# A change to a kernel

A Trainium2 kernel in raw Bass. Each change is traced through the code before it is run; then its result is given, and at the end why.

## The inputs

From the reference program:

~~~python
D_MODEL = 1024
BATCH = 1
SEQ = 256
DEPTH = 2
PLE_DIM = 256
EPS = 1e-6
N_ATTN_HEADS = 8
N_BUCKETS = 32
MAX_DISTANCE = 128
SC_WIDTH = D_MODEL // 2
CONV_WIDTH = 3
SWA_HEADS = N_ATTN_HEADS
SWA_KV_HEADS = 2
SWA_HEAD_DIM = (D_MODEL // 2) // SWA_HEADS
SWA_WINDOW = 128
SWA_BLOCK = 128
SWA_Q_WIDTH = SWA_HEADS * SWA_HEAD_DIM
SWA_KV_WIDTH = SWA_KV_HEADS * SWA_HEAD_DIM
D_IN_EVEN = 3 * SC_WIDTH + SWA_Q_WIDTH + 2 * SWA_KV_WIDTH
MOBA_HEADS = N_ATTN_HEADS
MOBA_HEAD_DIM = D_MODEL // MOBA_HEADS
MOBA_BLOCK = 256
MOBA_TOPK = 3
MOBA_Q_CHUNK = 32
D_FF = ((8 * D_MODEL // 3 + 127) // 128) * 128
N_EXPERTS = 8
TOP_K = 2
D_FF_EXPERT = 7 * D_MODEL // 2
N_EVEN = (DEPTH + 1) // 2
N_ODD = DEPTH // 2
kernel_name = "hybrid_conv_swa_moba_moe_trunk"
_drawn_inputs = setup_inputs
def setup_inputs(seed: int = 0) -> dict:
    key = jax.random.key(seed)
    ks = iter(jax.random.split(key, 40))
    f32 = jnp.float32
    def dense(shape, fan_in):
        return jax.random.normal(next(ks), shape, f32) * (fan_in ** -0.5)
    def gain(shape):
        return 1.0 + 0.05 * jax.random.normal(next(ks), shape, f32)
    return {
        "x": jax.random.normal(next(ks), (BATCH, SEQ, D_MODEL), f32),
        "p": jax.random.normal(next(ks), (DEPTH, BATCH, SEQ, PLE_DIM), f32),
        "rel_bias": 0.5 * jax.random.normal(next(ks), (N_BUCKETS, N_ATTN_HEADS), f32),
        "final_norm": gain((D_MODEL,)),
        "e_norm_mix": gain((N_EVEN, D_MODEL)),
        "e_w_in": dense((N_EVEN, D_MODEL, D_IN_EVEN), D_MODEL),
        "e_conv_w": dense((N_EVEN, CONV_WIDTH, SC_WIDTH), CONV_WIDTH),
        "e_sinks": 0.5 * jax.random.normal(next(ks), (N_EVEN, SWA_HEADS), f32),
        "e_w_out": dense((N_EVEN, SC_WIDTH + SWA_Q_WIDTH, D_MODEL), SC_WIDTH + SWA_Q_WIDTH),
        "e_norm_ffn": gain((N_EVEN, D_MODEL)),
        "e_ffn_gate": dense((N_EVEN, D_MODEL, D_FF), D_MODEL),
        "e_ffn_up": dense((N_EVEN, D_MODEL, D_FF), D_MODEL),
        "e_ffn_down": dense((N_EVEN, D_FF, D_MODEL), D_FF),
        "e_norm_ple": gain((N_EVEN, D_MODEL)),
        "e_ple_gate": dense((N_EVEN, D_MODEL, D_MODEL), D_MODEL),
        "e_ple_proj": dense((N_EVEN, PLE_DIM, D_MODEL), PLE_DIM),
        "o_norm_mix": gain((N_ODD, D_MODEL)),
        "o_w_qkv": dense((N_ODD, D_MODEL, 3 * D_MODEL), D_MODEL),
        "o_w_o": dense((N_ODD, D_MODEL, D_MODEL), D_MODEL),
        "o_norm_ffn": gain((N_ODD, D_MODEL)),
        "o_router": dense((N_ODD, D_MODEL, N_EXPERTS), D_MODEL),
        "o_exp_gate": dense((N_ODD, N_EXPERTS, D_MODEL, D_FF_EXPERT), D_MODEL),
        "o_exp_up": dense((N_ODD, N_EXPERTS, D_MODEL, D_FF_EXPERT), D_MODEL),
        "o_exp_down": dense((N_ODD, N_EXPERTS, D_FF_EXPERT, D_MODEL), D_FF_EXPERT),
        "o_norm_ple": gain((N_ODD, D_MODEL)),
        "o_ple_gate": dense((N_ODD, D_MODEL, D_MODEL), D_MODEL),
        "o_ple_proj": dense((N_ODD, PLE_DIM, D_MODEL), PLE_DIM),
    }
def setup_inputs(seed=0):
    import zlib
    import numpy as np
    out = dict(_drawn_inputs(seed))
    spreads = {}
    factors = {'e_sinks': 4.742, 'o_norm_ple': 66.872, 'e_norm_ple': 3.262, 'o_norm_mix': 2.96}
    for name, (base, spread) in spreads.items():
        noise = np.random.default_rng([zlib.crc32(name.encode()), seed]).standard_normal(out[name].shape)
        drawn = base * np.exp(spread * noise) if base else spread * noise
        out[name] = jnp.asarray(drawn.astype(out[name].dtype))
    for name, factor in factors.items():
        out[name] = (out[name] * factor).astype(out[name].dtype)
    return out
~~~

## The kernel

This version passes the check below. Parts that the changes do not touch are left out, as marked.

~~~python
from contextlib import ExitStack
import numpy as np
import concourse.bass as bass
from concourse import mybir
F32 = mybir.dt.float32
F32R = mybir.dt.float32r
I32 = mybir.dt.int32
U32 = mybir.dt.uint32
ALU = mybir.AluOpType
ACT = mybir.ActivationFunctionType
AX = mybir.AxisListType.X
P = 128
SEQ, D, HEADS, BUCKETS, PLE = 256, 1024, 8, 32, 256
TT = SEQ // P
KC = D // P
EPS = 1e-6
HALF = 512
MASKED = -1e30
DIAGS = 3 * P
SC = D // 2
SWA_D, SWA_KV, SWA_WINDOW = 64, 2, 128
MOBA_D = D // HEADS
D_FF = 2816
PAIRS = D_FF // (2 * P)
EXPERTS, TOP_K, D_FFE = 8, 2, 3584
BLOCKS = D_FFE // HALF
EXTRA = 3
JOBS = EXPERTS + EXTRA
TILE = 2048
RAW, SPLIT = 6, 3
Q0_T, KV_T, CONV_T = 0, 2, 3
OUT0_T = 9
FFN_T = 13
PLE0_T = FFN_T + 3 * PAIRS
QKV_T = PLE0_T + 5
OUT1_T = QKV_T + 3 * HEADS // 2
PROJ1_T = OUT1_T + 4
# ... lines 38 to 41 left out
C_IDENT, C_TRI, C_IOTA, C_ONES = 0, P, 2 * P, 3 * P
# ... lines 43 to 59 left out
    for layer, reach in ((0, SWA_WINDOW), (1, SEQ)):
# ... lines 61 to 65 left out
def trunk(nc, x, p, rel_bias, final_norm, e_norm_mix, e_w_in, e_conv_w, e_sinks, e_w_out,
# ... lines 67 to 69 left out
    gains = [e_norm_mix[0:1], e_norm_ffn[0:1], e_norm_ple[0:1], o_norm_mix[0:1], o_norm_ffn[0:1],
             o_norm_ple[0:1], final_norm.rearrange("(a d) -> a d", a=1)]
# ... lines 72 to 74 left out
    with ExitStack() as ctx:
        def sb(name, shape, dt=F32):
            return ctx.enter_context(nc.sbuf_tensor(name, shape, dt))
        def sem(name):
            return ctx.enter_context(nc.semaphore(name))
# ... lines 80 to 83 left out
        xn = sb("xn", [P, TT, D])
        x_hi = sb("x_hi", [P, KC, SEQ], F32R)
        x_lo = sb("x_lo", [P, KC, SEQ], F32R)
        m_hi = sb("m_hi", [P, KC, SEQ], F32R)
        m_lo = sb("m_lo", [P, KC, SEQ], F32R)
        p_hi = sb("p_hi", [P, 2, 2, SEQ], F32R)
        p_lo = sb("p_lo", [P, 2, 2, SEQ], F32R)
        r_raw = sb("r_raw", [P, KC, EXPERTS])
        r_hi = sb("r_hi", [P, KC, EXPERTS], F32R)
        r_lo = sb("r_lo", [P, KC, EXPERTS], F32R)
# ... lines 94 to 99 stand in the diff
        bias = sb("bias", [P, HEADS, DIAGS])
        sink = sb("sink", [P, HEADS])
        conv_w = sb("conv_w", [P, 3 * SC // P])
        ssq = sb("ssq", [P, 4, TT])
        rstd = sb("rstd", [P, TT])
# ... lines 105 to 107 left out
        diag = probT[0:HEADS].rearrange("p b n -> p (b n)")
# ... lines 109 to 114 stand in the diff
        taps = work[0:3 * SC // P, 4992:5120]
# ... lines 116 to 123 left out
        q1T = work[:, 0:2 * D].rearrange("p (j t) -> p j t", j=HEADS)
        k1T = work[:, 2 * D:4 * D].rearrange("p (j t) -> p j t", j=HEADS)
# ... lines 126 to 134 left out
        pick = work[:, 3 * D:3 * D + 2 * P].rearrange("p (t s) -> p t s", t=TT)
        pick_g = work[:, 3 * D + 2 * P:3 * D + 4 * P].rearrange("p (t s) -> p t s", t=TT)
# ... lines 137 to 145 left out
        jobs = sb("jobs", [P, JOBS + 1, 2, TT])
        job = sb("job", [P, 1, 2, TT])
        job_int = sb("job_int", [1, EXTRA + 2], I32)
# ... lines 149 to 152 left out
        iota = cst[:, C_IOTA:C_IOTA + P]
        E = EXPERTS
        R = lambda a, n: route[:, a:a + n]
        logit = R(0, 16).rearrange("p (t e) -> p t e", t=TT)
        top, negtop = R(16, 2), R(24, 2)
        ex = R(32, 16).rearrange("p (t e) -> p t e", t=TT)
        rank = R(48, 16).rearrange("p (t e) -> p t e", t=TT)
        chosen = R(64, 16).rearrange("p (t e) -> p t e", t=TT)
        gate = R(80, 16).rearrange("p (t e) -> p t e", t=TT)
        pos1 = R(96, 16).rearrange("p (t e) -> p t e", t=TT)
        den, rden = R(112, 2), R(114, 2)
        over, orank, eid = R(116, 8), R(124, 8), R(144, EXTRA + 2)
        is_o = R(320, EXTRA * E).rearrange("p (o e) -> p o e", o=EXTRA)
# ... lines 166 to 173 stand in the diff
        home = R(688, 16).rearrange("p (t e) -> p t e", t=TT)
        mine = R(704, 32).rearrange("p (k t e) -> p k t e", k=TOP_K, t=TT)
        picked = R(736, 32).rearrange("p (k t e) -> p k t e", k=TOP_K, t=TT)
        gated = R(768, 32).rearrange("p (k t e) -> p k t e", k=TOP_K, t=TT)
        shift, rows = R(800, 8), R(808, 4).rearrange("p (k t) -> p k t", k=TOP_K)
        over_pairs = R(816, 64).rearrange("p (e f) -> p e f", e=E)
        over_sum = R(880, 8)
        bank = [ctx.enter_context(nc.psum_tensor(f"bank{i}", [P, HALF], F32)) for i in range(8)]
        tile_loaded = [sem(f"tile_loaded{i}") for i in range(RAW)]
# ... lines 183 to 189 stand in the diff
        scaled_made = sem("scaled_made")
# ... lines 191 to 197 left out
        h_ready, squares_made, xn_ready = sem("h_ready"), sem("squares_made"), sem("xn_ready")
        xT_ready, x_hi_made, x_lo_made = sem("xT_ready"), sem("x_hi_made"), sem("x_lo_made")
# ... lines 200 to 206 stand in the diff
        silu_made, hid_made = sem("silu_made"), sem("hid_made")
        hid_hi_made, hid_lo_made = sem("hid_hi_made"), sem("hid_lo_made")
        gated_made = sem("gated_made")
        sig_made, proj_made = sem("sig_made"), sem("proj_made")
# ... lines 211 to 213 left out
        pick_made, gather_ready, xg_hi_made, xg_lo_made = sem("pick_made"), sem("gather_ready"), sem("xg_hi_made"), sem("xg_lo_made")
        job_read = sem("job_read")
# ... lines 216 to 221 left out
        ranked, pool_step, count_ready, xg_free = sem("ranked"), sem("pool_step"), sem("count_ready"), sem("xg_free")
        xg_scattered, xg_loaded = sem("xg_scattered"), sem("xg_loaded")
# ... lines 224 to 229 stand in the diff
            return eng.value_load(job_int[0:1, EXTRA + 1:EXTRA + 2], min_val=EXPERTS - 1, max_val=JOBS - 1)
        def at(k, j=None, b=None):
# ... lines 232 to 249 left out
        QUARTERS = [(half, t) for half in range(2) for t in range(TT)]
# ... lines 251 to 255 left out
        def _(sp):
# ... lines 257 to 328 left out
            sp.wait_ge(jobs_ready, 1)
            e = expert_of(last)
            blocks(e, last)
            rest(e, last, 6 * BLOCKS - 2)
# ... lines 333 to 341 stand in the diff
        def _(pool):
# ... lines 343 to 361 left out
            def link(ins):
                ins.then_inc(pool_step, 1)
                steps[0] += 1
                pool.wait_ge(pool_step, steps[0])
# ... lines 366 to 391 left out
            def find_rows():
# ... lines 393 to 405 left out
                for k in range(TOP_K):
                    sum_experts((gated[:, k], gate_of[:, k].unsqueeze(2)), (picked[:, k], rows[:, k].unsqueeze(2)))
# ... lines 408 to 418 stand in the diff
                                                xn[:, t], None).then_inc(xg_scattered, 16)
# ... lines 420 to 429 left out
                for k in range(TOP_K):
                    for t in range(TT):
# ... lines 432 to 444 stand in the diff
# ... lines 445 to 448 left out
            def split(n, slot=None, rounds=None):
                slot = n % RAW if slot is None else slot
                rounds = n // RAW if rounds is None else rounds
                act.wait_ge(tile_loaded[slot], 16 * rounds + 16)
                act.activation(w_hi[:, slot % SPLIT], raw[:, slot], ACT.Copy).then_inc(hi_made, 1)
            def load_table(use, function):
                act.activation(table_probe[:, use:use + 1], cst[0:1, 0:1], function)
            def step(n, slot=None, rounds=None):
                act.wait_ge(tile_used, n + 1)
                split(n + SPLIT if slot is None else None, None if slot is None else (slot + SPLIT) % RAW, rounds)
            def square(i, q):
# ... lines 460 to 466 stand in the diff
                    act.wait_ge(xT_ready, 4 * i + g + 1)
                    for k in range(2 * g, 2 * g + 2):
                        act.activation(x_hi[:, k, :], bank[TURN_BANKS[i][g]][:, (k % 2) * SEQ:(k % 2 + 1) * SEQ], ACT.Copy,
                                       scale=gainT[:, k, i:i + 1]).then_inc(x_hi_made, 1)
# ... lines 471 to 495 left out
            def attention(layer, lead, extra):
                first = layer * HEADS
                def exponentials(hd):
                    a = first + hd
                    s, st = score[:, a % 2], stat[:, a % 2]
                    act.wait_ge(negmax_ready, a + 1)
                    act.activation(s[:, 0:P], s[:, 0:P], ACT.Exp, bias=st[:, 1, 0:1], accum_out=st[:, 2, 0:1])
                    if layer == 0:
                        act.activation(st[:, 3, :], st[:, 1, :], ACT.Exp, bias=sink[:, hd:hd + 1])
                    act.activation(s[:, P:DIAGS], s[:, P:DIAGS], ACT.Exp, bias=st[:, 1, 1:2],
                                   accum_out=st[:, 2, 1:2]).then_inc(exp_made, 1)
                def output(hd):
# ... lines 508 to 516 stand in the diff
                        output(hd - 1)
                    act.wait_ge(probT_ready, first + hd + 1)
                    if hd == 0:
                        act.wait_ge(diag_stored, 16)
                    act.activation(probT[:, hd % 2], bank[6][:, 0:DIAGS], ACT.Copy).then_inc(probT_made, 1)
                    if hd + 2 < HEADS:
                        exponentials(hd + 2)
                output(HEADS - 1)
# ... lines 525 to 600 left out
            def qkv_tile(i):
                act.wait_ge(tile_used, QKV_T + i + 1)
                if i == 2:
# ... lines 604 to 609 stand in the diff
                                       scale=rstd[:, t:t + 1]).then_inc(v1_made, 1)
# ... lines 611 to 620 left out
            step(OUT1_T + 2)
# ... lines 622 to 644 stand in the diff
# ... lines 645 to 655 left out
            def block(b, j=None, y=False):
# ... lines 657 to 664 left out
                if y:
                    act.wait_ge(y_made, 2 * j + 2)
                    act.dma_start(y_dram[bass.ds(j * P, P), :], y_sb).then_inc(y_stored, 16)
# ... lines 668 to 670 left out
# ... lines 671 to 678 stand in the diff
# ... lines 679 to 700 left out
            norm(5, lambda: step(n - 1, (GATE1_T - 1) % RAW, (GATE1_T - 1 + SPLIT) // RAW + (JOB_TILES // RAW) * nj))
# ... lines 702 to 707 stand in the diff
            def three(dst, stat_hl, mov_hl, start, stop, tick=None):
                for i, (a, b) in enumerate(PASSES):
                    mm = pe.matmul(dst, stat_hl[a], mov_hl[b], start=start and i == 0, stop=stop and i == 2)
                if tick is not None:
                    mm.then_inc(tick, 1)
            def w_tile(slot, n):
                return [w[:, slot % SPLIT].rearrange("p (c n) -> p c n", n=n) for w in (w_hi, w_lo)]
            def both(pair, *at):
                return [t[at] for t in pair]
            XHL, MHL = (x_hi, x_lo), (m_hi, m_lo)
            ALL = slice(None)
            def wait_tile(n):
                pe.wait_ge(lo_made, n + 1)
# ... lines 721 to 753 left out
            def down_tile(n, a, c0, b0, start, stop, slot=None, last=False, norm=None, chunks=(0, 1), before=None):
                wait_tile(n)
                w = w_tile(n if slot is None else slot, D)
                for pos, b in enumerate(BANKS):
                    t, half = b // 2, b % 2
                    if before is not None and pos in before:
                        before[pos]()
                    if norm is not None and pos == 0:
                        wait_chunks(norm, 1)
                    for kk in chunks:
                        three(bank[b0 + b][:, :], both(a, ALL, c0 + kk, slice(t * P, (t + 1) * P)),
                              both(w, ALL, kk, slice(half * HALF, (half + 1) * HALF)),
                              start and kk == 0, stop and kk == 1,
                              None if kk == 0 else tile_used if b == 3 else sum_ready if last else None)
            def turn_x(i, half):
                for g in range(2 * half, 2 * half + 2):
                    pe.wait_ge(*((h_ready, 4 * (i - 1) + 2 * half + 2) if i else (xn_ready, 2 * half + 2)))
                    for k in range(2 * g, 2 * g + 2):
                        for t in range(TT):
                            at = k % 2 * SEQ + t * P
                            mm = pe.transpose(bank[TURN_BANKS[i][g]][:, at:at + P], (h if i else xn)[:, t, k * P:(k + 1) * P], ident)
                    mm.then_inc(xT_ready, 1)
# ... lines 776 to 779 left out
            def attention(layer, qT_of, kT_of, v_of, lead, extra, out_tile):
                def scores(hd):
                    a = layer * HEADS + hd
                    b = bank[4 + a % 2]
# ... lines 784 to 790 stand in the diff
                def output(hd):
                    a = layer * HEADS + hd
                    if layer == 1:
                        pe.wait_ge(v1_made, 2 * (hd // 2) + 2)
# ... lines 795 to 799 left out
# ... lines 800 to 808 stand in the diff
# ... lines 809 to 893 left out
            def acc_down(n, a, slot, last):
                wait_tile(n)
# ... lines 896 to 903 stand in the diff
                                           w[m][:, kk, half * HALF:(half + 1) * HALF], start=False,
                                           stop=last and (kk, i) == (1, 2), skip_group_check=True)
                    if b == 3:
                        mm.then_inc(tile_used, 1)
# ... lines 908 to 920 left out
            def gate(i, n, at, before=None):
                for g in range(4):
                    if i == 2 and g == 0:
                        wait_chunks(i, KC - 1)
                    down_tile(n + g, XHL, 2 * g, 4, g == 0, g == 3, at + g, last=g == 3, norm=i if g == 0 else None,
# ... lines 926 to 938 stand in the diff
                else:
                    wait_tile(QKV_T + i)
# ... lines 941 to 947 stand in the diff
                          before={3: lambda: turn_x(4, 0)} if (i, chunks) == (3, (1,)) else None)
# ... lines 949 to 966 left out
            for t in range(TT):
# ... lines 968 to 975 stand in the diff
# ... lines 976 to 978 left out
# ... lines 979 to 986 stand in the diff
                                       pick[:, t], start=t == 0, stop=t == TT - 1)
# ... lines 988 to 1008 left out
            def gate_up(k, j=None, b=None, rows=None, hid=None):
                for i in range(4):
                    if i == 2 and hid is not None:
# ... lines 1012 to 1018 stand in the diff
                              (i % 2, kk) == (0, 0), (i % 2, kk) == (1, 3), tile_used if kk == 3 else None)
# ... lines 1020 to 1035 left out
            def blocks(j):
# ... lines 1037 to 1039 left out
                with pe.Fori(2, BLOCKS - 1) as b:
# ... lines 1041 to 1050 stand in the diff
            with pe.Fori(0, last) as j:
# ... lines 1052 to 1054 left out
                gate_up(end - 2, j, rows=j + 1, hid=BLOCKS * j + BLOCKS)
# ... lines 1056 to 1062 stand in the diff
            down(end - 4, last, None, BLOCKS * last + (BLOCKS - 1), parts=(0,))
# ... lines 1064 to 1070 left out
        def _(ve):
            steps = [0]
            def link(ins):
                ins.then_inc(vec_step, 1)
                steps[0] += 1
                ve.wait_ge(vec_step, steps[0])
            def split(n, slot=None):
                slot = n % RAW if slot is None else slot % RAW
# ... lines 1079 to 1092 stand in the diff
                ve.wait_ge(rstd_made, i + 1)
            def rstd_diag():
                for t in range(TT):
                    ve.tensor_scalar(rdiag[:, t * P:(t + 1) * P], ident, rstd[:, t:t + 1], None, ALU.mult).then_inc(rdiag_made, 1)
            def lows(i, halves=(0, 1)):
                for k in [4 * half + c for half in halves for c in range(4)]:
                    ve.wait_ge(x_hi_made, KC * i + k // 2 * 2 + 2)
                    src = bank[TURN_BANKS[i][k // 2]][:, (k % 2) * SEQ:(k % 2 + 1) * SEQ]
                    ve.scalar_tensor_tensor(out=x_lo[:, k, :], in0=src, scalar=gainT[:, k, i:i + 1], in1=x_hi[:, k, :],
# ... lines 1102 to 1113 stand in the diff
                    at, src = h[:, t, half * HALF:(half + 1) * HALF], bank[first + 2 * t + half][:, :]
# ... lines 1115 to 1119 left out
            def attention(layer, scale, lead, extra):
                first = layer * HEADS
                def maxima(hd):
                    a = first + hd
                    s, st = score[:, a % 2], stat[:, a % 2]
# ... lines 1125 to 1132 stand in the diff
                        ve.tensor_scalar(st[:, 1, :], st[:, 0, :], sink[:, hd:hd + 1], -1.0, ALU.max, ALU.mult)\
                            .then_inc(negmax_ready, 1)
                    else:
                        ve.tensor_scalar(st[:, 1, :], st[:, 0, :], -1.0, None, ALU.mult).then_inc(negmax_ready, 1)
                def output(hd):
# ... lines 1138 to 1146 stand in the diff
                    ve.wait_ge(exp_made, a + 1)
# ... lines 1148 to 1274 left out
            lows(3)
# ... lines 1276 to 1349 stand in the diff
                    at = h[:, t, half * HALF:(half + 1) * HALF]
                    ve.tensor_tensor(at, at, bank[4 + 2 * t + half][:, :], ALU.add).then_inc(h_ready, 1)
# ... lines 1352 to 1366 left out
            def block(b, j=None):
# ... lines 1368 to 1372 left out
# ... lines 1373 to 1383 stand in the diff
# ... lines 1384 to 1386 left out
            with ve.Fori(0, last) as j:
# ... lines 1388 to 1390 left out
# ... lines 1391 to 1397 stand in the diff
# ... lines 1398 to 1427 left out
~~~

## The check

Each version is built for the chip and then run in the instruction-level simulator with its race detector on. The run must end, and the outputs must be finite and agree with the reference within bounds. A version can fail by a data race, a semaphore race, a deadlock, NaN or inf, wrong values, a read of memory that it has not written, or a refusal by the build. The simulator fills memory that was never written with NaN and refuses most reads of bytes that still belong to an earlier tile. The race detector takes semaphore waits and drains, with what follows from them, as order. Queue order serves between TensorE's matmuls and transposes, except in the row-tile case below; on another engine it does not order a compute instruction's write after an earlier compute instruction's read, whatever the distance. It also counts as data races, when nothing orders them, two engines on one PSUM bank and 32-partition quadrant, reads included; two matmuls from different row tiles of one tiling mode into one bank and quadrant; and two Pool instructions in which different Q7 cores both read or both write the same 16 partitions, the cores being counted from each operand's start partition. A wait on an engine's compute instruction covers its earlier compute instructions. Most reads of SBUF or PSUM bytes last written under another tensor's name are refused, padding included.

## Change 1, to the kernel above

~~~diff
--- before.py
+++ after.py
@@ -94,6 +94,7 @@
         zeros_r = sb("zeros_r", [P, P], F32R)
         gain = sb("gain", [P, D])
         gainT = sb("gainT", [P, KC, 6])
+        q_scale = sb("q_scale", [P, TT])
         rrow = sb("rrow", [P, SEQ])
         cst = sb("cst", [P, C_END])
         rel = sb("rel", [BUCKETS + 1, HEADS])
@@ -109,6 +110,7 @@
         work = sb("work", [P, 6 * D])
         gain_rows = work[0:6, 0:D]
         rdiag = score[:, 0, 0:SEQ]
+        hg = work[:, 4 * D:6 * D].rearrange("p (t n) -> p t n", t=TT)
         gated_up = work[:, 2 * HALF:3 * HALF]
         proj1 = bias[:, 0:6].rearrange("p h m -> p (h m)")[:, 0:2 * D].rearrange("p (b n) -> p b n", b=4)
         oh = work[0:BUCKETS + 1, 4224:4992]
@@ -166,8 +168,8 @@
         eid_terms = R(352, EXTRA * E).rearrange("p (o e) -> p o e", o=EXTRA)
         terms = R(384, 4 * EXTRA * E).rearrange("p (q t o e) -> p q t o e", q=2, t=TT, o=EXTRA)
         sums = R(512, 4 * EXTRA).rearrange("p (q t o) -> p q t o", q=2, t=TT)
-        tmp = R(160, 64).rearrange("p (e f) -> p e f", e=E)
-        tmp2 = R(224, 64).rearrange("p (e f) -> p e f", e=E)
+        tmp = R(160, 128).rearrange("p (t e f) -> p t e f", t=TT, e=E)
+        tmp2 = R(888, 128).rearrange("p (t e f) -> p t e f", t=TT, e=E)
         before = cst[:, C_BEFORE:C_EIDX].rearrange("p (e f) -> p e f", e=E)
         eidx = cst[:, C_EIDX:C_END]
         spill = R(672, 16).rearrange("p (t e) -> p t e", t=TT)
@@ -183,7 +185,7 @@
         hi_made, lo_made, tile_used = sem("hi_made"), sem("lo_made"), sem("tile_used")
         x_loaded, cst_loaded = [sem("x_loaded0"), sem("x_loaded1")], sem("cst_loaded")
         diag_in_loaded, aux_loaded = sem("diag_in_loaded"), sem("aux_loaded")
-        gain_rows_loaded, last_gain_loaded = sem("gain_rows_loaded"), sem("last_gain_loaded")
+        gain_rows_loaded, gain_loaded = sem("gain_rows_loaded"), sem("gain_loaded")
         gainT_ready, gainT_made = sem("gainT_ready"), sem("gainT_made")
         rstd_made, rdiag_made = sem("rstd_made"), sem("rdiag_made")
         rrow_ready, rrow_made, rows_scaled = sem("rrow_ready"), sem("rrow_made"), sem("rows_scaled")
@@ -200,7 +202,7 @@
         vec_step = sem("vec_step")
         q0_made, kv0_made, c_made, b_made = sem("q0_made"), sem("kv0_made"), sem("c_made"), sem("b_made")
         conv_hi_made, conv_lo_made, conv_made = sem("conv_hi_made"), sem("conv_lo_made"), sem("conv_made")
-        qk1_made, v1_made = sem("qk1_made"), sem("v1_made")
+        q1_made, k1_made, v1_made = sem("q1_made"), sem("k1_made"), sem("v1_made")
         scores_ready, negmax_ready, exp_made = sem("scores_ready"), sem("negmax_ready"), sem("exp_made")
         probs_ready, probT_ready, probT_made = sem("probs_ready"), sem("probT_ready"), sem("probT_made")
         oT_ready, oT_hi_made, oT_lo_made = sem("oT_ready"), sem("oT_hi_made"), sem("oT_lo_made")
@@ -224,6 +226,8 @@
         y_stored, y_rows_stored, y_gathered = sem("y_stored"), sem("y_rows_stored"), sem("y_gathered")
         out_stored = sem("out_stored")
         sum_ready = sem("sum_ready")
+        h_weighted, early_out, late_out = sem("h_weighted"), sem("early_out"), sem("late_out")
+        gates_made, proj_ready = sem("gates_made"), sem("proj_ready")
         block = ctx.enter_context(nc.Block())
         def last_job(eng):
             eng.wait_ge(count_ready, 1)
@@ -333,9 +337,9 @@
             nj = last + 1
             for i in range(4):
                 load(JOB_TILES * nj + (GATE1_T + i), rows_of(o_ple_gate[0], i), slot=(GATE1_T + i) % RAW)
-            for q in range(4):
-                t, cols = q // 2, slice(q % 2 * HALF, (q % 2 + 1) * HALF)
-                sp.wait_ge(xn_ready, 4 + q + 1)
+            for q in (2, 0, 3, 1):
+                (half, t), cols = QUARTERS[q], slice(q // 2 * HALF, (q // 2 + 1) * HALF)
+                sp.wait_ge(late_out if half else early_out, t + 1)
                 sp.dma_start(out[0, t * P:(t + 1) * P, cols], xn[:, t, cols]).then_inc(out_stored, 16)
             sp.wait_ge(out_stored, 16 * 4)
         @block.gpsimd
@@ -408,11 +412,10 @@
                 pool.tensor_scalar(row_of[:, :, :], rows, -1.0, None, ALU.add).then_inc(rows_made, 1)
             def route_rows():
                 pool.wait_ge(xg_zeroed, 16)
-                pool.wait_ge(ranked, 2)
+                pool.wait_ge(ranked, 1 + TT)
                 rank_experts()
                 find_rows()
                 pool.wait_ge(rows_made, 1)
-                pool.wait_ge(rows_scaled, 2)
                 for k in range(TOP_K):
                     for t in range(TT):
                         pool.indirect_dma_start(xg_dram, bass.IndirectOffsetOnAxis(ap=row_of[:, k, t:t + 1], axis=0),
@@ -432,13 +435,28 @@
                         pool.indirect_dma_start(y_of[k][t], None, y_dram,
                                                 bass.IndirectOffsetOnAxis(ap=row_of[:, k, t:t + 1], axis=0))\
                             .then_inc(y_gathered, 16)
-            pool.dma_start(gain[:, :], bass.AP(tensor=gains[6].tensor, offset=gains[6].offset, ap=[[0, P], [1, D]]))\
-                .then_inc(last_gain_loaded, 16)
+                pool.wait_ge(gain_loaded, 32)
+                for q, (half, t) in enumerate(QUARTERS):
+                    cols = slice(half * HALF, (half + 1) * HALF)
+                    pool.wait_ge(h_ready, 4 * 6 + q + 1)
+                    pool.tensor_tensor(hg[:, t, cols], h[:, t, cols], gain[:, cols], ALU.mult).then_inc(h_weighted, 1)
+            def load_gain(i):
+                pool.dma_start(gain[:, :], bass.AP(tensor=gains[i].tensor, offset=gains[i].offset, ap=[[0, P], [1, D]]))\
+                    .then_inc(gain_loaded, 16)
+            load_gain(4)
             pool.wait_ge(x_lo_made, 2 * KC)
             pool.memset(zero_rows, 0.0).then_inc(zero_rows_made, 1)
             pool.wait_ge(zero_rows_made, 1)
             pool.dma_start(xg_dram.rearrange("(j p) d -> p j d", p=P),
                            zero_rows.unsqueeze(1).broadcast_to((P, JOBS, D))).then_inc(xg_zeroed, 16)
+            pool.wait_ge(gain_loaded, 16)
+            pool.wait_ge(rstd_made, 5)
+            for t in range(TT):
+                pool.tensor_scalar(xn[:, t], h[:, t], rstd[:, t:t + 1], None, ALU.mult).then_inc(rows_scaled, 1)
+                pool.wait_ge(rows_scaled, 2 * t + 1)
+                pool.tensor_tensor(xn[:, t], xn[:, t], gain[:, :], ALU.mult).then_inc(rows_scaled, 1)
+            pool.wait_ge(rows_scaled, 2 * TT)
+            load_gain(6)
             route_rows()
         @block.scalar
         def _(act):
@@ -460,7 +478,7 @@
                 half, t = QUARTERS[q] if i else (q % 2, q // 2)
                 act.wait_ge(*((h_ready, 4 * (i - 1) + q + 1) if i else (x_loaded[t], 16)))
                 at = slice(half * HALF, (half + 1) * HALF)
-                act.activation(xn[:, t, at], h[:, t, at], ACT.Square, scale=D ** -0.5,
+                act.activation(xn[:, t, at], h[:, t, at], ACT.Square, scale=(2 * D) ** -0.5,
                                accum_out=ssq[:, half, t:t + 1]).then_inc(squares_made, 1)
             def highs(i, half):
                 for g in range(2 * half, 2 * half + 2):
@@ -508,9 +526,12 @@
                     act.wait_ge(oT_ready, first + hd + 1)
                     dst, src = head_out(layer, hd, m_hi)
                     act.activation(dst, src, ACT.Copy).then_inc(oT_hi_made, 1)
+                if layer == 1:
+                    lead()
                 exponentials(0)
                 exponentials(1)
-                lead()
+                if layer == 0:
+                    lead()
                 for hd in range(HEADS):
                     extra(hd)
                     if hd:
@@ -604,6 +625,9 @@
                     act.wait_ge(xg_zeroed, 16)
                     act.wait_ge(y_stored, 16)
                 pair, part = i // 3, i % 3
+                if part == 0:
+                    act.activation(q1T[:, 2 * pair:2 * pair + 2], bank[i % 4][:, :].rearrange("p (j t) -> p j t", j=2),
+                                   ACT.Copy).then_inc(q1_made, 1)
                 if part == 2:
                     for t in range(TT):
                         act.activation(v1[:, t, pair * 2 * P:(pair + 1) * 2 * P], bank[i % 4][:, t * SEQ:(t + 1) * SEQ], ACT.Copy,
@@ -622,23 +646,19 @@
             norm(4, lambda: step(OUT1_T + 3))
             act.wait_ge(logitT_ready, 1)
             act.activation(logitT, bank[4][0:EXPERTS, 0:SEQ], ACT.Copy).then_inc(logitT_made, 1)
-            act.wait_ge(rstd_made, 5)
-            for t in range(TT):
-                act.activation(xn[:, t], h[:, t], ACT.Copy, scale=rstd[:, t:t + 1]).then_inc(rows_scaled, 1)
             act.wait_ge(route_exp_ready, 1)
             for t in range(TT):
                 act.activation(route[:, 32 + 8 * t:40 + 8 * t], route[:, 8 * t:8 * t + 8], ACT.Exp,
                                bias=route[:, 24 + t:25 + t]).then_inc(route_exp_made, 1)
             load_table(3, ACT.Silu)
-            act.wait_ge(tile_used, PROJ1_T + 1)
-            for b in range(4):
+            def projected(b):
+                act.wait_ge(*((tile_used, PROJ1_T + 1) if b == 3 else (proj_ready, b + 1)))
                 act.activation(proj1[:, b], bank[b][:, :], ACT.Copy).then_inc(proj_made, 1)
-            def gathered(j):
-                for half in range(2):
+            def gathered(j, halves=(0, 1)):
+                for half in halves:
                     act.wait_ge(gather_ready, 2 * j + (half + 1))
-                    for c in range(4):
-                        act.activation(x_hi[:, 4 * half + c, 0:P], bank[4 + half][:, c * P:(c + 1) * P], ACT.Copy,
-                                       scale=gainT[:, 4 * half + c, 4:5]).then_inc(xg_hi_made, 1)
+                    act.activation(x_hi[:, 4 * half:4 * half + 4, 0:P],
+                                   bank[4 + half][:, :].rearrange("p (c t) -> p c t", c=4), ACT.Copy).then_inc(xg_hi_made, 1)
             def st(k, j=None, b=None):
                 n = MOE_T + k
                 r = (n + SPLIT) // RAW
@@ -671,8 +691,13 @@
                 hidT_of(hid)
                 st(0, j, b)
                 st(1, j, b)
-            gathered(0)
-            split(PROJ1_T + SPLIT)
+            gathered(0, (0,))
+            projected(0)
+            projected(1)
+            gathered(0, (1,))
+            step(PROJ1_T)
+            projected(2)
+            projected(3)
             st(0)
             st(1)
             silu_of()
@@ -702,6 +727,11 @@
             step(n, GATE1_T % RAW, (GATE1_T + SPLIT) // RAW + (JOB_TILES // RAW) * nj)
             sigmoids(4, n + 3)
             norm(6, None)
+            act.wait_ge(h_weighted, 2)
+            act.wait_ge(rstd_made, 7)
+            for half, t in QUARTERS[:2]:
+                cols = slice(half * HALF, (half + 1) * HALF)
+                act.activation(xn[:, t, cols], hg[:, t, cols], ACT.Copy, scale=rstd[:, t:t + 1]).then_inc(early_out, 1)
         PASSES = ((0, 1), (1, 0), (0, 0))
         @block.tensor
         def _(pe):
@@ -784,7 +814,8 @@
                     if hd >= 2:
                         pe.wait_ge(negmax_ready, a - 1)
                     if layer == 1:
-                        pe.wait_ge(qk1_made, 2 * (hd // 2) + 2)
+                        pe.wait_ge(q1_made, hd // 2 + 1)
+                        pe.wait_ge(k1_made, hd // 2 + 1)
                     q, k = qT_of(hd), kT_of(hd)
                     pe.matmul(b[:, 0:P], q[:, 0:P], k[:, 0:P], start=True, stop=True)
                     pe.matmul(b[:, P:DIAGS], q[:, P:SEQ], k, start=True, stop=True).then_inc(scores_ready, 1)
@@ -800,9 +831,12 @@
                     pe.matmul(o[:, 0:P], v[0], pT[:, 0:P], start=True, stop=True)
                     pe.matmul(o[:, P:SEQ], v[0], pT[:, P:2 * P], start=True, stop=False)
                     pe.matmul(o[:, P:SEQ], v[1], pT[:, 2 * P:DIAGS], start=False, stop=True).then_inc(oT_ready, 1)
+                if layer == 1:
+                    lead()
                 scores(0)
                 scores(1)
-                lead()
+                if layer == 0:
+                    lead()
                 for hd in range(HEADS):
                     a = layer * HEADS + hd
                     extra(hd)
@@ -896,8 +930,6 @@
                 w = w_tile(slot, D)
                 for b in BANKS:
                     t, half = b // 2, b % 2
-                    if last and b == 3:
-                        turn_x(2, 0)
                     for kk in range(2):
                         for i, (s, m) in enumerate(PASSES):
                             mm = pe.matmul(bank[4 + b][:, :], a[s][:, kk, t * P:(t + 1) * P],
@@ -926,13 +958,13 @@
                               before=before if g == 0 else None)
                     if g == 0:
                         wait_chunks(i, KC - 1)
-            down_tile(PLE0_T, (p_hi[:, 0], p_lo[:, 0]), 0, 0, True, True, before={2: lambda: turn_x(2, 1)})
+            down_tile(PLE0_T, (p_hi[:, 0], p_lo[:, 0]), 0, 0, True, True, before={0: lambda: turn_x(2, 0), 2: lambda: turn_x(2, 1)})
             gate(2, PLE0_T + 1, PLE0_T + 1)
             turn_x(3, 0)
             def qkv_tile(i):
                 if i >= 4:
-                    pe.wait_ge(*((v1_made, 2 * ((i - 4) // 3) + 2) if (i - 4) % 3 == 2 else
-                                 (qk1_made, 2 * ((i - 4) // 3) + (i - 4) % 3 + 1)))
+                    made, each = ((q1_made, 1), (k1_made, 1), (v1_made, 2))[(i - 4) % 3]
+                    pe.wait_ge(made, each * ((i - 4) // 3 + 1))
                 if i % 3 < 2:
                     up_tile(QKV_T + i, i % 4, norm=None if i else 3,
                             between=(lambda: row_of_rstd(2)) if i == 1 else None)
@@ -941,7 +973,8 @@
                     token_tile(QKV_T + i, i % 4, 0, 2 * P, tile_used)
             def out_tile(i, chunks=(0, 1)):
                 if i == 0:
-                    pe.wait_ge(qk1_made, 8)
+                    pe.wait_ge(q1_made, 4)
+                    pe.wait_ge(k1_made, 4)
                     pe.wait_ge(v1_made, 8)
                 pe.wait_ge(oT_lo_made, HEADS + 2 * i + 1 + chunks[-1])
                 down_tile(OUT1_T + i, MHL, 2 * i, 0, i == 0, i == 3, last=i == 3, chunks=chunks,
@@ -968,8 +1001,15 @@
                 mm = pe.transpose(bank[5][:, t * EXPERTS:(t + 1) * EXPERTS], logitT[:, t * P:(t + 1) * P],
                                   cst[0:EXPERTS, C_IDENT:C_IDENT + EXPERTS])
             mm.then_inc(logits_ready, 1)
-            PHL = (p_hi[:, 1], p_lo[:, 1])
-            down_tile(PROJ1_T, PHL, 0, 0, True, True, chunks=(0,))
+            def proj(kk, banks):
+                wait_tile(PROJ1_T)
+                w = w_tile(PROJ1_T, D)
+                for b in banks:
+                    t, half = b // 2, b % 2
+                    three(bank[b][:, :], (p_hi[:, 1, kk, t * P:(t + 1) * P], p_lo[:, 1, kk, t * P:(t + 1) * P]),
+                          both(w, ALL, kk, slice(half * HALF, (half + 1) * HALF)), kk == 0, kk == 1,
+                          (tile_used if b == 3 else proj_ready) if kk == 1 else None)
+            proj(0, range(4))
             pe.wait_ge(chosen_ready, 1)
             tri, ones = cst[:, C_TRI:C_TRI + P], cst[:, C_ONES:C_ONES + P]
             chosen = [route[:, 64 + 8 * t:72 + 8 * t] for t in range(TT)]
@@ -979,8 +1019,8 @@
             pe.matmul(bank[5][:, 16:24], ones, chosen[0], start=True, stop=False)
             pe.matmul(bank[5][:, 16:24], ones, chosen[1], start=False, stop=True).then_inc(ranks_ready, 1)
             def gather_first():
-                pe.wait_ge(pick_made, 1)
-                pe.wait_ge(rows_scaled, 2)
+                pe.wait_ge(pick_made, TT)
+                pe.wait_ge(rows_scaled, 2 * TT)
                 for c in range(KC):
                     for t in range(TT):
                         mm = pe.matmul(bank[4 + c // 4][:, (c % 4) * P:(c % 4 + 1) * P], xn[:, t, c * P:(c + 1) * P],
@@ -1012,7 +1052,7 @@
                         turn(hid)
                     wait_tile(at(k + i, j, b))
                     if rows is not None and i < 2:
-                        pe.wait_ge(xg_lo_made, KC * rows + 4 * (i + 1))
+                        pe.wait_ge(xg_lo_made, 2 * rows + (i + 1))
                     w = w_tile(MOE_T + k + i, HALF)
                     for kk in range(4):
                         three(bank[i // 2][:, :], both(XHL, ALL, 4 * (i % 2) + kk, slice(0, P)), both(w, ALL, kk),
@@ -1041,10 +1081,12 @@
                     down(2, j, b, BLOCKS * j + b)
                     gate_up(4, j, b, hid=BLOCKS * j + b + 1)
             end = 6 * BLOCKS
-            down_tile(PROJ1_T, PHL, 0, 0, True, True, chunks=(1,))
+            proj(1, (0, 1))
             gather_first()
+            proj(1, (2, 3))
+            pe.wait_ge(proj_made, 2)
+            gate_up(0, rows=0)
             pe.wait_ge(proj_made, 4)
-            gate_up(0, rows=0)
             pe.wait_ge(e_silu_made, 1)
             gate_up(4, hid=1)
             last = last_job(pe)
@@ -1056,7 +1098,7 @@
                 down(end + 2, j, None, BLOCKS * j + BLOCKS, stop=True)
                 gate_up(end + 4, j, hid=BLOCKS * j + (BLOCKS + 1))
             blocks(last)
-            pe.wait_ge(pick_made, 2)
+            pe.wait_ge(pick_made, 2 * TT)
             for t in range(TT):
                 mm = pe.transpose(bank[3][:, t * P:(t + 1) * P], pick_g[:, t], ident)
             mm.then_inc(pickT_ready, 1)
@@ -1079,14 +1121,16 @@
                 ve.wait_ge(hi_made, n + 1)
                 ve.tensor_tensor(w_lo[:, slot % SPLIT], raw[:, slot], w_hi[:, slot % SPLIT], ALU.subtract).then_inc(lo_made, 1)
             def rsqrt(i):
-                v, a, b, y = ssq[:, 0], ssq[:, 2], ssq[:, 3], rstd[:, :]
+                v, a, y = ssq[:, 0], ssq[:, 2], rstd[:, :]
                 ve.wait_ge(squares_made, 4 * (i + 1))
-                link(ve.scalar_tensor_tensor(out=v, in0=v, scalar=EPS, in1=ssq[:, 1], op0=ALU.add, op1=ALU.add))
-                link(ve.tensor_scalar(y.bitcast(I32), v.bitcast(I32), -0.5, float(0x5F3759DF), ALU.mult, ALU.add))
+                link(ve.scalar_tensor_tensor(out=v, in0=v, scalar=EPS / 2, in1=ssq[:, 1], op0=ALU.add, op1=ALU.add))
+                link(ve.tensor_scalar(y.bitcast(I32), v.bitcast(I32), -0.5, float(0x5F3759DF - (1 << 22) - (1 << 31)), ALU.mult, ALU.add))
                 for n in range(3):
-                    link(ve.tensor_tensor(a, y, y, ALU.mult))
-                    link(ve.scalar_tensor_tensor(out=b, in0=a, scalar=-0.5, in1=v, op0=ALU.mult, op1=ALU.mult))
-                    ins = ve.scalar_tensor_tensor(out=y, in0=b, scalar=1.5, in1=y, op0=ALU.add, op1=ALU.mult)
+                    for t in range(TT):
+                        ins = ve.scalar_tensor_tensor(out=a[:, t:t + 1], in0=y[:, t:t + 1], scalar=v[:, t:t + 1], in1=y[:, t:t + 1],
+                                                      op0=ALU.mult, op1=ALU.mult)
+                    link(ins)
+                    ins = ve.scalar_tensor_tensor(out=y, in0=a, scalar=-1.5, in1=y, op0=ALU.add, op1=ALU.mult)
                     if n < 2:
                         link(ins)
                 ins.then_inc(rstd_made, 1)
@@ -1102,12 +1146,10 @@
                                             op0=ALU.mult, op1=ALU.subtract).then_inc(x_lo_made, 1)
             def last_norm():
                 rsqrt(6)
-                ve.wait_ge(last_gain_loaded, 16)
-                for t in range(TT):
-                    for half in range(2):
-                        at = slice(half * HALF, (half + 1) * HALF)
-                        ve.scalar_tensor_tensor(out=xn[:, t, at], in0=h[:, t, at], scalar=rstd[:, t:t + 1], in1=gain[:, at],
-                                                op0=ALU.mult, op1=ALU.mult).then_inc(xn_ready, 1)
+                ve.wait_ge(h_weighted, 4)
+                for half, t in QUARTERS[2:]:
+                    at = slice(half * HALF, (half + 1) * HALF)
+                    ve.tensor_scalar(xn[:, t, at], hg[:, t, at], rstd[:, t:t + 1], None, ALU.mult).then_inc(late_out, 1)
             def add_banks(first, done, n):
                 for half, t in QUARTERS:
                     wait_sum(ve, done, 2 * t + half, n)
@@ -1125,8 +1167,12 @@
                     ve.wait_ge(scores_ready, a + 1)
                     if hd == 0:
                         ve.wait_ge(bias_loaded[layer], 32)
-                    link(ve.scalar_tensor_tensor(out=s, in0=bank[4 + a % 2][:, 0:DIAGS], scalar=scale, in1=bias[:, hd, ::-1],
-                                                 op0=ALU.mult, op1=ALU.add))
+                    parts = ((slice(0, DIAGS), scale),) if layer == 0 else \
+                        ((slice(0, P), scale[:, 0:1]), (slice(P, DIAGS), scale[:, 1:2]))
+                    for cols, factor in parts:
+                        ins = ve.scalar_tensor_tensor(out=s[:, cols], in0=bank[4 + a % 2][:, cols], scalar=factor,
+                                                      in1=bias[:, hd, ::-1][:, cols], op0=ALU.mult, op1=ALU.add)
+                    link(ins)
                     ve.tensor_reduce(st[:, 0, 0:1], s[:, 0:P], AX, ALU.max)
                     link(ve.tensor_reduce(st[:, 0, 1:2], s[:, P:DIAGS], AX, ALU.max))
                     if layer == 0:
@@ -1138,9 +1184,12 @@
                     ve.wait_ge(oT_hi_made, first + hd + 1)
                     dst, src = head_out(layer, hd, m_lo)
                     ve.tensor_tensor(dst, src, head_out(layer, hd, m_hi)[0], ALU.subtract).then_inc(oT_lo_made, 1)
+                if layer == 1:
+                    lead()
                 maxima(0)
                 maxima(1)
-                lead()
+                if layer == 0:
+                    lead()
                 for hd in range(HEADS):
                     a = first + hd
                     s, st = score[:, a % 2], stat[:, a % 2]
@@ -1276,74 +1325,77 @@
             split(PLE0_T + 3 + SPLIT)
             rsqrt(3)
             rstd_diag()
+            link(ve.tensor_scalar(q_scale[:, :], rstd[:, :], MOBA_D ** -0.5, None, ALU.mult))
             split(PLE0_T + 4 + SPLIT)
-            def scale_qk(i):
+            def scale_k(i):
                 pair, part = i // 3, i % 3
-                if part < 2:
+                if part == 1:
                     ve.wait_ge(tile_used, QKV_T + i + 1)
-                    if i == 0:
+                    if i == 1:
                         ve.wait_ge(rrow_made, 2)
-                    ve.tensor_tensor((q1T, k1T)[part][:, 2 * pair:2 * pair + 2], bank[i % 4][:, :].rearrange("p (j t) -> p j t", j=2),
-                                     rrow[:, :].unsqueeze(1).broadcast_to((P, 2, SEQ)), ALU.mult).then_inc(qk1_made, 1)
+                    ve.tensor_tensor(k1T[:, 2 * pair:2 * pair + 2], bank[i % 4][:, :].rearrange("p (j t) -> p j t", j=2),
+                                     rrow[:, :].unsqueeze(1).broadcast_to((P, 2, SEQ)), ALU.mult).then_inc(k1_made, 1)
                 split(QKV_T + i + SPLIT)
             def beside1(hd):
                 for i in qkv_beside(hd):
-                    scale_qk(i)
+                    scale_k(i)
                 if hd >= HEADS - 2:
                     split(OUT1_T + hd - HEADS + 2 + SPLIT)
-            scale_qk(0)
-            scale_qk(1)
-            attention(1, MOBA_D ** -0.5, lambda: scale_qk(2), beside1)
+            scale_k(0)
+            scale_k(1)
+            attention(1, q_scale, lambda: scale_k(2), beside1)
             add_banks(0, 3, OUT1_T + 3)
             lows(4)
             rsqrt(4)
-            split(OUT1_T + 2 + SPLIT)
             ve.wait_ge(logits_ready, 1)
             for t in range(TT):
                 ins = ve.tensor_scalar(logit[:, t], bank[5][:, t * E:(t + 1) * E], rstd[:, t:t + 1], None, ALU.mult)
             link(ins)
             link(ve.tensor_reduce(top, logit, AX, ALU.max))
             ve.tensor_scalar(negtop, top, -1.0, None, ALU.mult).then_inc(route_exp_ready, 1)
-            for t in range(TT):
-                mine = logit[:, t].unsqueeze(2).broadcast_to((P, E, E))
-                other = logit[:, t].unsqueeze(1).broadcast_to((P, E, E))
-                ve.tensor_tensor(tmp, other, mine, ALU.is_gt)
-                link(ve.tensor_tensor(tmp2, other, mine, ALU.is_equal))
-                link(ve.tensor_tensor(tmp2, tmp2, before, ALU.mult))
-                link(ve.tensor_tensor(tmp, tmp, tmp2, ALU.add))
-                link(ve.tensor_reduce(rank[:, t], tmp, AX, ALU.add))
+            mine = logit.unsqueeze(3).broadcast_to((P, TT, E, E))
+            other = logit.unsqueeze(2).broadcast_to((P, TT, E, E))
+            ve.tensor_tensor(tmp, other, mine, ALU.is_gt)
+            link(ve.tensor_tensor(tmp2, other, mine, ALU.is_equal))
+            link(ve.tensor_tensor(tmp2, tmp2, before.unsqueeze(1).broadcast_to((P, TT, E, E)), ALU.mult))
+            link(ve.tensor_tensor(tmp, tmp, tmp2, ALU.add))
+            link(ve.tensor_reduce(rank, tmp, AX, ALU.add))
             ve.tensor_scalar(chosen, rank, TOP_K - 0.5, None, ALU.is_lt).then_inc(chosen_ready, 1)
             ve.wait_ge(chosen_ready, 1)
             ve.wait_ge(route_exp_made, 2)
             link(ve.tensor_tensor(ex, ex, chosen, ALU.mult))
             link(ve.tensor_reduce(den, ex, AX, ALU.add))
-            link(ve.reciprocal(rden, den))
-            for t in range(TT):
-                link(ve.tensor_scalar(gate[:, t], ex[:, t], rden[:, t:t + 1], None, ALU.mult))
+            ve.reciprocal(rden, den).then_inc(gates_made, 1)
             ve.wait_ge(ranks_ready, 1)
-            link(ve.tensor_scalar(over, bank[5][:, 2 * E:3 * E], P + 0.5, None, ALU.is_gt))
-            ve.tensor_reduce(eid[:, EXTRA + 1:EXTRA + 2], over, AX, ALU.add)
             link(ve.scalar_tensor_tensor(out=pos1, in0=bank[5][:, 0:2 * E].rearrange("p (t e) -> p t e", t=TT),
                                          scalar=1.0, in1=chosen, op0=ALU.add, op1=ALU.mult))
+            ve.tensor_scalar(over, bank[5][:, 2 * E:3 * E], P + 0.5, None, ALU.is_gt).then_inc(ranked, 1)
             for t in range(TT):
-                ve.tensor_scalar(jobs[:, 0:E, 0, t], pos1[:, t], -1.0, None, ALU.add).then_inc(ranked, 1)
-                link(ve.tensor_copy(jobs[:, 0:E, 1, t], gate[:, t]))
-            def picks(j, gated):
+                ve.tensor_scalar(pick[:, t], iota, pos1[:, t, 0:1], -1.0, ALU.subtract, ALU.is_equal).then_inc(pick_made, 1)
+            def share_routes():
+                ve.wait_ge(ranked, 1)
+                link(ve.tensor_reduce(eid[:, EXTRA + 1:EXTRA + 2], over, AX, ALU.add))
+                ve.tensor_scalar(job_int[:, EXTRA + 1:EXTRA + 2], eid[0:1, EXTRA + 1:EXTRA + 2], float(EXPERTS - 1), None, ALU.add)\
+                    .then_inc(count_ready, 1)
+                ve.wait_ge(gates_made, 1)
+                for t in range(TT):
+                    ve.tensor_scalar(jobs[:, 0:E, 0, t], pos1[:, t], -1.0, None, ALU.add)
+                    ins = ve.tensor_scalar(gate[:, t], ex[:, t], rden[:, t:t + 1], None, ALU.mult)
+                link(ins)
+                for t in range(TT):
+                    ve.tensor_copy(jobs[:, 0:E, 1, t], gate[:, t]).then_inc(ranked, 1)
+            def gated_picks(j):
                 ve.tensor_copy(job[:, :, :, :], jobs[:, bass.ds(j, 1), :, :]).then_inc(job_read, 1)
-                ve.wait_ge(job_read, 1 + gated)
+                ve.wait_ge(job_read, 1)
                 for t in range(TT):
-                    if gated:
-                        ins = ve.tensor_scalar(pick_g[:, t], iota, job[:, 0, 0, t:t + 1], job[:, 0, 1, t:t + 1], ALU.is_equal, ALU.mult)
-                    else:
-                        ins = ve.tensor_scalar(pick[:, t], iota, job[:, 0, 0, t:t + 1], None, ALU.is_equal)
-                ins.then_inc(pick_made, 1)
-            def gathered(j):
-                for half in range(2):
-                    ve.wait_ge(xg_hi_made, KC * j + 4 * (half + 1))
-                    for c in range(4):
-                        ve.scalar_tensor_tensor(out=x_lo[:, 4 * half + c, 0:P], in0=bank[4 + half][:, c * P:(c + 1) * P],
-                                                scalar=gainT[:, 4 * half + c, 4:5], in1=x_hi[:, 4 * half + c, 0:P],
-                                                op0=ALU.mult, op1=ALU.subtract).then_inc(xg_lo_made, 1)
+                    ve.tensor_scalar(pick_g[:, t], iota, job[:, 0, 0, t:t + 1], job[:, 0, 1, t:t + 1], ALU.is_equal, ALU.mult)\
+                        .then_inc(pick_made, 1)
+            def gathered(j, halves=(0, 1)):
+                for half in halves:
+                    ve.wait_ge(xg_hi_made, 2 * j + (half + 1))
+                    at = x_lo[:, 4 * half:4 * half + 4, 0:P]
+                    ve.tensor_tensor(at, bank[4 + half][:, :].rearrange("p (c t) -> p c t", c=4),
+                                     x_hi[:, 4 * half:4 * half + 4, 0:P], ALU.subtract).then_inc(xg_lo_made, 1)
             def scattered():
                 for q, (half, t) in enumerate(QUARTERS):
                     ve.wait_ge(scatter_ready, q + 1)
@@ -1373,11 +1425,11 @@
                 hidT_of(b if j is None else BLOCKS * j + b)
                 lo(0, j, b)
                 hidden_of(b, j)
-            picks(0, False)
-            ve.tensor_scalar(job_int[:, EXTRA + 1:EXTRA + 2], eid[0:1, EXTRA + 1:EXTRA + 2], float(EXPERTS - 1), None, ALU.add)\
-                .then_inc(count_ready, 1)
+            split(OUT1_T + 2 + SPLIT)
+            gathered(0, (0,))
+            share_routes()
+            gathered(0, (1,))
             split(OUT1_T + 3 + SPLIT)
-            gathered(0)
             split(PROJ1_T + SPLIT)
             for k in range(3):
                 lo(k)
@@ -1391,7 +1443,7 @@
                 with ve.Fori(BLOCKS, BLOCKS + 2) as b:
                     block(b, j)
             ve.wait_ge(jobs_ready, 1)
-            picks(last, True)
+            gated_picks(last)
             for b in range(2, BLOCKS):
                 block(b, last)
                 if b > 2:
~~~

### Trace

1. The hunks in order.
 - Buffers: new `q_scale`; `hg` = `work[:, 4*D:6*D]`; `tmp` becomes route columns 160–287 and `tmp2` 888–1015.
 - Semaphores: `gain_loaded` replaces `last_gain_loaded`, `q1_made`/`k1_made` replace `qk1_made`, and `h_weighted`, `early_out`, `late_out`, `gates_made`, `proj_ready` are new.
 - sp: output stores wait on `early_out`/`late_out`.
 - Pool: `ranked` target 1+TT; row scaling with gain 4 in `xn`; gain 6 load; `hg = h * gain`.
 - ACT: squares scaled by `(2*D)**-0.5`; `lead` order; q copies; row scaling removed; `projected` per bank; wide `gathered` copies; two early output quarters.
 - PE: q1/k1 waits, `turn_x(2, 0)` moved, `proj` split in parts, changed `pick_made`, `rows_scaled`, `xg_lo_made` counts.
 - VE: `rsqrt`, `last_norm`, `maxima`, `scale_k`, batched ranking, `share_routes`, `gathered`.

2. Does the new `rsqrt` still give a positive 1/sqrt? Squares now sum to m/2, and `EPS / 2` matches. Halving v lowers its bits by 2^23, so `-0.5*bits` rises by 2^22, which the constant subtracts. The further `-(1 << 31)` sets the sign bit: for m near 1 the result is about -1.08e9, inside int32, so the start is -y0. Each trip makes `a = y*v*y`, then `y = (a - 1.5)*y`, which is a Newton step with a sign flip. Three trips give +y1, -y2, +y3. The two column writes of `a` share one `link` on the later instruction, which covers the earlier. The next trip's write of `a` follows the linked read. The value is right.

3. Attention layer 1. q is copied unscaled and k carries `rrow`, so the query's rstd must enter at the scores. `parts` applies `q_scale[:, 0:1]` to columns 0–127 (query tile 0) and `[:, 1:2]` to the rest (query tile 1), matching the two matmuls in `scores`. `q_scale` is written and linked before `attention(1, ...)`. For bank reuse, `qkv_tile(i)` with i=4 waits `q1_made >= 1`, i=5 `k1_made >= 1`, i=6 `v1_made >= 2`: the readers of tiles 0, 1 and 2. These agree with the three producers.

4. Row scaling on Pool. It waits `gain_loaded >= 16` and `rstd_made >= 5`. For t=0 the `tensor_scalar` brings `rows_scaled` to 1, the wait is `2*0+1`, and the product brings it to 2; for t=1 the values are 3, wait 3, then 4. `load_gain(6)` overwrites `gain` after `rows_scaled >= 4`, so the reads have ended. PE's `gather_first` waits `2*TT` = 4. All operands are SBUF, which Pool may use. The gain now sits in `xn`, so dropping `gainT` in `gathered` is consistent.

5. Routing. `before` is broadcast over t, and `tmp` and `tmp2` have shape (P,2,8,8). `pick` compares `iota - pos1` with -1: a chosen row matches at pos1-1, and an unchosen row (pos1 = 0) matches nothing in a nonnegative iota. `ranked` goes 1 on `over`, then 2 and 3 on the `jobs` copies, so Pool's wait for 3 is met. PE rewrites bank 5 after `pick_made >= 2`, and those instructions follow both VE reads of bank 5, so the wait covers them. The width of `route` is in left-out lines; column 1015 cannot be checked against it.

6. `proj`. The first half runs on banks 0–3 with kk=0. Later `proj(1, (0, 1))` ticks `proj_ready` to 2, then `(2, 3)` ticks it to 3 and b=3 ticks `tile_used`. ACT's `projected` waits 1, 2, 3, then `tile_used >= PROJ1_T + 1`. ACT takes gather half 0 first; PE reaches the gather without waiting on ACT's `projected`. `gate_up(0)` writes banks 0 and 1 after `proj_made >= 2`. `xg_lo_made` rises by one per half, matching `2*rows + (i+1)`. No cycle arises here.

7. The final norm: is every wait in its new chain satisfiable? Pool runs
`pool.wait_ge(h_ready, 4 * 6 + q + 1)`, that is 25, 26, 27, 28 for q = 0..3, before each `h_weighted` increment. The numbering of `h_ready` is fixed by `square`: `h_ready, 4 * (i - 1) + q + 1` for i of at least 1. Norm 1 waits 1..4 after the first residual add, norm 5 waits 17..20, and norm 6 waits 21..24. `turn_x` uses the same `4 * (i - 1)` base.

8. Could more than 24 increments exist? The trunk has six residual updates: mix, FFN and PLE in each of two layers, with mixture experts as the second FFN. The printed producers tick once per quarter. Norm 6 reads the finished h at 21..24, so the last update supplies exactly those. An additional four ticks before it would let the norms read an unfinished h; an additional four after it would need a later update of h, and `norm(6, None)` closes the trunk. Parts of the PLE add are in left-out lines, but the waits printed for norm 6 pin its count at 24.

9. The consequence at run time: `h_ready` stops at 24 and Pool stays at its wait for 25, so `h_weighted` stays 0. ACT then holds at `act.wait_ge(h_weighted, 2)` after its norm 6 work, and VE at `ve.wait_ge(h_weighted, 4)` after `rsqrt(6)`. `early_out` and `late_out` remain 0, so sp holds at `late_out if half else early_out` with target t+1, and the four `out_stored` increments are never issued. Nothing else increments these semaphores.

10. The rest of the tail. `xn` quarters are written by ACT (half 0) and VE (half 1) after `rstd_made >= 7` or the VE equivalent, both later than the squares that use `xn` as scratch. No overlap appears. The store order `(2, 0, 3, 1)` with `t + 1` matches which quarter each tick covers: q=2 is half 1, t=0.

11. Weighing: the arithmetic, routing and bank changes close on printed lines; the unseen width of `route` is only a possible refusal. The wait for 25 on a semaphore whose count ends at 24 holds on every schedule. The forecast is that the run stops with Pool, ACT, VE and sp waiting in the final norm.

Verdict before the run: it deadlocks (chance of passing: 6 in 100).

### Result

The version deadlocked.

~~~text
DeadlockException: Deadlock detected!
simulate(): machine quiescent with 11 timeline(s) still parked — deadlock:
  The program has branches, so an instruction said to be still to come may never run.
  Core 0: PL is stuck at I-855 (TensorTensor, kernel.py:442): h_ready (Sem137) is 24 and must be >= 25. Everything found on this core that adds to it has run; DVE I-6351 (TensorTensor, kernel.py:1317) is the last in program order.
  Core 0: DVE is stuck at I-6373 (TensorScalarPtr, kernel.py:1152): h_weighted (Sem207) is 0 and must be >= 4. PL I-855 (TensorTensor, kernel.py:442) would add 1, but PL is stuck at it; 3 more instructions would add to it.
  Core 0: PE is stuck at I-6383 (EventSemaphore, just after kernel.py:740): barrier_Pool_Activation_PE_DVE_SP_release (Sem97) is 0 and must be >= 1. PL I-6390 (EventSemaphore) would add 4, but comes 7 instructions after I-855, where PL is stuck.
  Core 0: SP is stuck at I-660 (DMACopy, kernel.py:343): late_out (Sem209) is 0 and must be >= 1. DVE I-6373 (TensorScalar
~~~

## Trying a fix

Steps 7 to 9 found it: PL's line in the message has `h_ready` at 24 against the wait for 25 at I-855, where `4 * 6 + q + 1` should use the base `4 * (i - 1)` with i = 6. DVE's `h_weighted` 0 of 4 and SP's `late_out` 0 of 1 follow from it; the message is cut at SP's entry.

~~~diff
--- before.py
+++ after.py
@@ -439,5 +439,5 @@
                 for q, (half, t) in enumerate(QUARTERS):
                     cols = slice(half * HALF, (half + 1) * HALF)
-                    pool.wait_ge(h_ready, 4 * 6 + q + 1)
+                    pool.wait_ge(h_ready, 4 * 5 + q + 1)
                     pool.tensor_tensor(hg[:, t, cols], h[:, t, cols], gain[:, cols], ALU.mult).then_inc(h_weighted, 1)
             def load_gain(i):
~~~

The waits become 21 to 24, the same counts that norm 6 takes for the same quarters, and `h_ready` reached 24 in the run. Pool then gives `h_weighted` its four ticks, which frees ACT, DVE and SP. The new risk is what the stop hid: `hg` lies over `work[:, 4 * D:6 * D]`, whose last users are partly in left-out lines, and the final values have not yet been compared. The rest of the kernel ran without a reported race, so a pass is likely. Chance of passing: 85 in 100.

The patched version passed the check.

The pass confirms that the targets 21 to 24 are met and that the tail behind them, the overlay of `hg` on `work` included, runs clean with values within bounds; the patched version was not run on a chip. The patch cures the fault: each product still waits for its own quarter's last add. It gives up no part of the change and adds no order beyond that.

## Why change 1 failed

A wait above the highest value that its semaphore reaches is never met; the rule comes from the code and the message. Before the change Pool read no final h: the product stood on VE after `rsqrt(6)`, whose `squares_made` wait follows ACT's norm 6 squares and so the last adds.

A chip would hang too (not run); the Trainium skill's page on debugging hangs names unsatisfiable semaphore waits as a cause of kernel hangs.

The trace in hindsight. The forecast was right, by the true cause. Steps 7 to 9 decided it, and they hold. The message confirms the final count, which step 8 inferred from norm 6's waits because part of the last PLE add is in left-out lines. ACT's hold at `act.wait_ge(h_weighted, 2)` follows from the code; the printed part of the message does not show it. The width of `route`, left open in step 5, is settled as far as the check goes: the patched version leaves `tmp2` alone and passed.

To carry over. When a change adds a wait on an existing counting semaphore, compute its last target and compare it with the count that the increments reach. Where not all of them can be seen, compare it with the count that an existing consumer of the same event awaits; here norm index 6 goes with base `4 * (6 - 1)`.
